# Attention row maxima moved to their own four-slot buffer, with maximum and exponential work issued ahead of the branch merge

A Trainium2 kernel in raw Bass, reviewed for correctness before it was run.

## The reference

~~~python
import math
import jax, jax.numpy as jnp
from jax import lax
import numpy as np
D_MODEL = 1024
BATCH = 1
SEQ = 1024
DEPTH = 1
DEC_BATCH = 8
DEC_SEQ = 1
PAST_LEN = 2048
PAGE_SIZE = 128
HEAD_DIM = 64
MIX_WIDTH = D_MODEL
N_HEADS_A = MIX_WIDTH // 2 // HEAD_DIM
N_HEADS_B = MIX_WIDTH // 2 // HEAD_DIM
N_KV_B = N_HEADS_B // 4
GQA_GROUP = N_HEADS_B // N_KV_B
A_PATTERNS = ((128, 1), (512, 4), (2048, 16))
A_WINDOW_MAX = 2048
B_WINDOW = 128
BLK = 128
D_FF = 2816
NUM_BUCKETS = 32
MAX_DISTANCE = 2048
N_HEADS_TOTAL = N_HEADS_A + N_HEADS_B
ALPHA = (2 * DEPTH) ** 0.25
BETA = (8 * DEPTH) ** -0.25
LN_EPS = 1e-5
NEG = -1e30
SCALE = HEAD_DIM ** -0.5
PROJ_COLS = 3 * N_HEADS_A * HEAD_DIM + N_HEADS_B * HEAD_DIM + 2 * N_KV_B * HEAD_DIM
kernel_name = "hymba_dilated_swa_sink_macaron_deepnorm_step"
def t5_bucket(n):
    max_exact = NUM_BUCKETS // 2
    nf = jnp.maximum(n, 1).astype(jnp.float32)
    large = max_exact + (jnp.log(nf / max_exact) / math.log(MAX_DISTANCE / max_exact)
                         * (NUM_BUCKETS - max_exact)).astype(jnp.int32)
    return jnp.where(n < max_exact, n, jnp.minimum(large, NUM_BUCKETS - 1))
def layer_norm(x, g, b):
    xf = x.astype(jnp.float32)
    mu = jnp.mean(xf, -1, keepdims=True)
    var = jnp.mean(jnp.square(xf - mu), -1, keepdims=True)
    return ((xf - mu) * lax.rsqrt(var + LN_EPS) * g + b).astype(x.dtype)
def swiglu(h, wg, wu, wd):
    return (jax.nn.silu(h @ wg) * (h @ wu)) @ wd
def softmax_parts(s, sink):
    m = jnp.max(s, -1, keepdims=True)
    if sink is not None:
        m = jnp.maximum(m, sink)
    p = jnp.exp(s - m)
    den = jnp.sum(p, -1, keepdims=True)
    if sink is not None:
        den = den + jnp.exp(sink - m)
    return p, den, m
def banded_attn(q, k, v, bias_heads, step, win_units, sink):
    N, L, Hk, G, hd = q.shape
    nb = L // BLK
    qb = q.reshape(N, nb, BLK, Hk, G, hd)
    kb = k.reshape(N, nb, BLK, Hk, hd)
    vb = v.reshape(N, nb, BLK, Hk, hd)
    pad = ((0, 0), (1, 0), (0, 0), (0, 0), (0, 0))
    kk = jnp.concatenate([jnp.pad(kb, pad)[:, :-1], kb], axis=2)
    vv = jnp.concatenate([jnp.pad(vb, pad)[:, :-1], vb], axis=2)
    dist = jnp.arange(BLK)[:, None] + BLK - jnp.arange(2 * BLK)[None, :]
    valid = (dist >= 0) & (dist <= win_units)
    bias = bias_heads[t5_bucket(jnp.maximum(dist, 0) * step)].astype(jnp.float32)
    bias = jnp.where(valid[..., None], bias, NEG)
    bias = bias.transpose(2, 0, 1).reshape(Hk, G, BLK, 2 * BLK)
    first = (jnp.arange(nb)[:, None] == 0) & (jnp.arange(2 * BLK)[None, :] < BLK)
    s = jnp.einsum('nbqhgd,nbkhd->nbhgqk', qb, kk).astype(jnp.float32) * SCALE + bias
    s = jnp.where(first[None, :, None, None, None, :], NEG, s)
    sink_b = None if sink is None else sink.astype(jnp.float32).reshape(1, 1, Hk, G, 1, 1)
    p, den, m = softmax_parts(s, sink_b)
    o = jnp.einsum('nbhgqk,nbkhd->nbqhgd', p, vv.astype(jnp.float32))
    o = o / den[..., 0].transpose(0, 1, 4, 2, 3)[..., None]
    lse = (m + jnp.log(den))[..., 0].transpose(0, 1, 4, 2, 3)
    return o.reshape(N, L, Hk, G, hd), lse.reshape(N, L, Hk, G)
def gathered_attn(q, kfull, vfull, base, bias_heads, step, win_units, sink):
    N, T, Hk, G, hd = q.shape
    i = jnp.arange(win_units + 1)
    idx = base + jnp.arange(T)[:, None] - step * i[None, :]
    valid = idx >= 0
    idxc = jnp.maximum(idx, 0)
    kg = kfull[:, idxc]
    vg = vfull[:, idxc]
    bias = bias_heads[t5_bucket(i * step)].astype(jnp.float32).T.reshape(Hk, G, win_units + 1)
    s = jnp.einsum('nthgd,ntkhd->nthgk', q, kg).astype(jnp.float32) * SCALE + bias
    s = jnp.where(valid[None, :, None, None, :], s, NEG)
    sink_b = None if sink is None else sink.astype(jnp.float32).reshape(1, 1, Hk, G, 1)
    p, den, m = softmax_parts(s, sink_b)
    o = jnp.einsum('nthgk,ntkhd->nthgd', p, vg.astype(jnp.float32)) / den
    return o, (m + jnp.log(den))[..., 0]
def split_proj(h, w_in):
    na = N_HEADS_A * HEAD_DIM
    nq = N_HEADS_B * HEAD_DIM
    nkv = N_KV_B * HEAD_DIM
    pre = h.shape[:-1]
    proj = h @ w_in
    qa, ka, va, qb, kb, vb = jnp.split(proj, [na, 2 * na, 3 * na, 3 * na + nq, 3 * na + nq + nkv], axis=-1)
    return (qa.reshape(*pre, N_HEADS_A, HEAD_DIM), ka.reshape(*pre, N_HEADS_A, HEAD_DIM),
            va.reshape(*pre, N_HEADS_A, HEAD_DIM), qb.reshape(*pre, N_KV_B, GQA_GROUP, HEAD_DIM),
            kb.reshape(*pre, N_KV_B, HEAD_DIM), vb.reshape(*pre, N_KV_B, HEAD_DIM))
def merge_branches(outs, lses):
    w = jax.nn.softmax(jnp.stack(lses), axis=0)
    return jnp.einsum('rbsh,rbshd->bshd', w, jnp.stack(outs))
def mixer_prompt(h, w_in, w_out, sinks, rel_bias):
    Bn, S, _ = h.shape
    qa, ka, va, qb, kb, vb = split_proj(h, w_in)
    outs, lses = [], []
    for window, dil in A_PATTERNS:
        L = S // dil
        Lp = -(-L // BLK) * BLK
        def to_res(t):
            t = t.reshape(Bn, L, dil, N_HEADS_A, HEAD_DIM).transpose(0, 2, 1, 3, 4)
            t = t.reshape(Bn * dil, L, N_HEADS_A, HEAD_DIM)
            return jnp.pad(t, ((0, 0), (0, Lp - L), (0, 0), (0, 0)))
        o, lse = banded_attn(to_res(qa)[:, :, :, None, :], to_res(ka), to_res(va),
                             rel_bias[:, :N_HEADS_A], dil, window // dil, None)
        o = o[:, :L, :, 0].reshape(Bn, dil, L, N_HEADS_A, HEAD_DIM).transpose(0, 2, 1, 3, 4)
        lse = lse[:, :L, :, 0].reshape(Bn, dil, L, N_HEADS_A).transpose(0, 2, 1, 3)
        outs.append(o.reshape(Bn, S, N_HEADS_A, HEAD_DIM))
        lses.append(lse.reshape(Bn, S, N_HEADS_A))
    oa = merge_branches(outs, lses)
    ob, _ = banded_attn(qb, kb, vb, rel_bias[:, N_HEADS_A:], 1, B_WINDOW, sinks)
    mixed = jnp.concatenate([oa.reshape(Bn, S, -1), ob.reshape(Bn, S, -1)], -1).astype(h.dtype)
    ra = min(A_WINDOW_MAX, S)
    rb = min(B_WINDOW, S)
    return mixed @ w_out, ka[:, S - ra:], va[:, S - ra:], kb[:, S - rb:], vb[:, S - rb:]
def mixer_sample(h, ca_k, ca_v, cb_k, cb_v, w_in, w_out, sinks, rel_bias):
    Bn, T, _ = h.shape
    qa, ka, va, qb, kb, vb = split_proj(h, w_in)
    kfa = jnp.concatenate([ca_k, ka.astype(ca_k.dtype)], 1)
    vfa = jnp.concatenate([ca_v, va.astype(ca_v.dtype)], 1)
    outs, lses = [], []
    for window, dil in A_PATTERNS:
        o, lse = gathered_attn(qa[:, :, :, None, :], kfa, vfa, ca_k.shape[1],
                               rel_bias[:, :N_HEADS_A], dil, window // dil, None)
        outs.append(o[:, :, :, 0])
        lses.append(lse[:, :, :, 0])
    oa = merge_branches(outs, lses)
    kfb = jnp.concatenate([cb_k, kb.astype(cb_k.dtype)], 1)
    vfb = jnp.concatenate([cb_v, vb.astype(cb_v.dtype)], 1)
    ob, _ = gathered_attn(qb, kfb, vfb, cb_k.shape[1], rel_bias[:, N_HEADS_A:], 1, B_WINDOW, sinks)
    mixed = jnp.concatenate([oa.reshape(Bn, T, -1), ob.reshape(Bn, T, -1)], -1).astype(h.dtype)
    return mixed @ w_out, ka, va, kb, vb
def trunk(x, c, mixer, w_ada, b_ada, ffn1_wg, ffn1_wu, ffn1_wd, ffn2_wg, ffn2_wu, ffn2_wd, ln_g, ln_b):
    ak, av, bk, bv = [], [], [], []
    for l in range(DEPTH):
        mod = (jax.nn.silu(c) @ w_ada[l] + b_ada[l]).reshape(c.shape[0], 9, 1, D_MODEL)
        h = x * (1 + mod[:, 1]) + mod[:, 0]
        x = layer_norm(ALPHA * x + 0.5 * mod[:, 2] * swiglu(h, ffn1_wg[l], ffn1_wu[l], ffn1_wd[l]),
                       ln_g[l, 0], ln_b[l, 0])
        h = x * (1 + mod[:, 4]) + mod[:, 3]
        out, k_a, v_a, k_b, v_b = mixer(l, h)
        x = layer_norm(ALPHA * x + mod[:, 5] * out, ln_g[l, 1], ln_b[l, 1])
        h = x * (1 + mod[:, 7]) + mod[:, 6]
        x = layer_norm(ALPHA * x + 0.5 * mod[:, 8] * swiglu(h, ffn2_wg[l], ffn2_wu[l], ffn2_wd[l]),
                       ln_g[l, 2], ln_b[l, 2])
        ak.append(k_a); av.append(v_a); bk.append(k_b); bv.append(v_b)
    return x, jnp.stack(ak), jnp.stack(av), jnp.stack(bk), jnp.stack(bv)
def setup_inputs(seed: int = 0) -> dict:
    key = jax.random.key(seed)
    ks = jax.random.split(key, 24)
    def nrm(k, shape, s):
        return jax.random.normal(k, shape, jnp.float32) * s
    a_rows = min(A_WINDOW_MAX, PAST_LEN)
    b_rows = min(B_WINDOW, PAST_LEN)
    na = N_HEADS_A * HEAD_DIM
    nq = N_HEADS_B * HEAD_DIM
    nkv = N_KV_B * HEAD_DIM
    col_scale = jnp.concatenate([jnp.ones((2 * na,), jnp.float32), jnp.full((na,), BETA, jnp.float32),
                                 jnp.ones((nq + nkv,), jnp.float32), jnp.full((nkv,), BETA, jnp.float32)])
    return {
        "x_prompt": nrm(ks[0], (BATCH, SEQ, D_MODEL), 1.0),
        "x_sample": nrm(ks[1], (DEC_BATCH, DEC_SEQ, D_MODEL), 1.0),
        "cache_a_k": nrm(ks[2], (DEPTH, DEC_BATCH, a_rows, N_HEADS_A, HEAD_DIM), 1.0),
        "cache_a_v": nrm(ks[3], (DEPTH, DEC_BATCH, a_rows, N_HEADS_A, HEAD_DIM), BETA),
        "cache_b_k": nrm(ks[4], (DEPTH, DEC_BATCH, b_rows, N_KV_B, HEAD_DIM), 1.0),
        "cache_b_v": nrm(ks[5], (DEPTH, DEC_BATCH, b_rows, N_KV_B, HEAD_DIM), BETA),
        "c_prompt": nrm(ks[6], (BATCH, D_MODEL), 1.0),
        "c_sample": nrm(ks[7], (DEC_BATCH, D_MODEL), 1.0),
        "rel_bias": nrm(ks[8], (NUM_BUCKETS, N_HEADS_TOTAL), 0.5),
        "w_ada": nrm(ks[9], (DEPTH, D_MODEL, 9 * D_MODEL), 0.5 * D_MODEL ** -0.5),
        "b_ada": nrm(ks[10], (DEPTH, 9 * D_MODEL), 0.02),
        "ffn1_wg": nrm(ks[11], (DEPTH, D_MODEL, D_FF), D_MODEL ** -0.5),
        "ffn1_wu": nrm(ks[12], (DEPTH, D_MODEL, D_FF), D_MODEL ** -0.5),
        "ffn1_wd": nrm(ks[13], (DEPTH, D_FF, D_MODEL), BETA * D_FF ** -0.5),
        "w_in": nrm(ks[14], (DEPTH, D_MODEL, PROJ_COLS), D_MODEL ** -0.5) * col_scale,
        "w_out": nrm(ks[15], (DEPTH, MIX_WIDTH, D_MODEL), BETA * MIX_WIDTH ** -0.5),
        "sinks": nrm(ks[16], (DEPTH, N_HEADS_B), 0.5),
        "ffn2_wg": nrm(ks[17], (DEPTH, D_MODEL, D_FF), D_MODEL ** -0.5),
        "ffn2_wu": nrm(ks[18], (DEPTH, D_MODEL, D_FF), D_MODEL ** -0.5),
        "ffn2_wd": nrm(ks[19], (DEPTH, D_FF, D_MODEL), BETA * D_FF ** -0.5),
        "ln_g": 1.0 + nrm(ks[20], (DEPTH, 3, D_MODEL), 0.05),
        "ln_b": nrm(ks[21], (DEPTH, 3, D_MODEL), 0.05),
    }
def reference(x_prompt, x_sample, cache_a_k, cache_a_v, cache_b_k, cache_b_v, c_prompt, c_sample,
              rel_bias, w_ada, b_ada, ffn1_wg, ffn1_wu, ffn1_wd, w_in, w_out, sinks,
              ffn2_wg, ffn2_wu, ffn2_wd, ln_g, ln_b):
    def mix_p(l, h):
        return mixer_prompt(h, w_in[l], w_out[l], sinks[l], rel_bias)
    def mix_s(l, h):
        return mixer_sample(h, cache_a_k[l], cache_a_v[l], cache_b_k[l], cache_b_v[l],
                            w_in[l], w_out[l], sinks[l], rel_bias)
    y_prompt, pak, pav, pbk, pbv = trunk(x_prompt, c_prompt, mix_p, w_ada, b_ada, ffn1_wg, ffn1_wu, ffn1_wd,
                                         ffn2_wg, ffn2_wu, ffn2_wd, ln_g, ln_b)
    y_sample, sak, sav, sbk, sbv = trunk(x_sample, c_sample, mix_s, w_ada, b_ada, ffn1_wg, ffn1_wu, ffn1_wd,
                                         ffn2_wg, ffn2_wu, ffn2_wd, ln_g, ln_b)
    return (y_prompt, y_sample, pak, pav, pbk, pbv, sak, sav, sbk, sbv)
_drawn_inputs = setup_inputs
def setup_inputs(seed=0):
    import zlib
    import numpy as np
    out = dict(_drawn_inputs(seed))
    spreads = {}
    factors = {'cache_a_k': 8.0,
     'cache_a_v': 7.274,
     'cache_b_k': 7.281,
     'cache_b_v': 5.932,
     'rel_bias': 8.0,
     'sinks': 64.0}
    for name, (base, spread) in spreads.items():
        noise = np.random.default_rng([zlib.crc32(name.encode()), seed]).standard_normal(out[name].shape)
        drawn = base * np.exp(spread * noise) if base else spread * noise
        out[name] = __import__('jax').numpy.asarray(drawn.astype(out[name].dtype))
    for name, factor in factors.items():
        out[name] = (out[name] * factor).astype(out[name].dtype)
    return out
~~~

## The kernel before

This version passed the check below.

Parts that the change does not touch are left out, as marked.

~~~python
import math
from contextlib import ExitStack
import numpy as np
import concourse.bass as bass
from concourse import mybir
P = 128
D = 1024
KT = D // P
TP = 1024
NS = 8
T = TP + NS
TB = TP // P
NG = 3
TG = T // NG
PG = TG - NS
FF = 2816
FT = FF // P
CH = FT // 2
HD = 64
NH = 8
PT = 18
TQA, TKA, TVA, TQB, TKB, TVB = 0, 4, 8, 12, 16, 17
MODS = 9
MT = MODS * KT
NC1 = 1 + NS
ALPHA = 2.0 ** 0.25
EPS = 1e-5
NEG = -1e30
UNIT_D = NG * KT
F32 = mybir.dt.float32
F32R = mybir.dt.float32r
ALU = mybir.AluOpType
ACT = mybir.ActivationFunctionType
AXX = mybir.AxisListType.X
# ... lines 35 to 49 left out
OUTPUTS = [("y_prompt", (1, TP, D)), ("y_sample", (NS, 1, D)),
# ... lines 51 to 60 left out
EXT = 3 * P
STEPS_OF = (1, 4, 16, 1)
# ... lines 63 to 75 left out
def build(nc, io):
    ctx = ExitStack()
    with ctx:
        arena = Arena(nc)
        def sem(name):
            return ctx.enter_context(nc.semaphore(name))
        def dram(name, shape):
            return nc.dram_tensor(name, shape, F32, kind="Internal").ap()
        off = 0
        Y = arena.at("Y", [P, KT, T], F32, off); off += 4 * KT * T
        HOFF = off
        Hhi = arena.at("Hhi", [P, KT, T], F32R, off); off += 4 * KT * T
        Hlo = arena.at("Hlo", [P, KT, T], F32R, off); off += 4 * KT * T
        WOFF = off
# ... lines 90 to 97 left out
        RAW = []
# ... lines 99 to 113 left out
        BIG = off
        projT = arena.at("projT", [P, PT, T], F32, BIG)
        PROJ_END = BIG + up32(4 * PT * T)
        SIL, GF = [], []
# ... lines 118 to 127 left out
        LNOFF = off
        ADA = []
# ... lines 130 to 133 left out
        SQ = arena.at("SQ", [P, KT, TG], F32, o); o += 4 * KT * TG
        HF = arena.at("HF", [P, KT, TG], F32, o); o += 4 * KT * TG
        SUM = arena.at("SUM", [P, TG], F32, o); o += up32(4 * TG)
        RSTD = arena.at("RSTD", [P, TG], F32, o); o += up32(4 * TG)
        XTOK = arena.at("XTOK", [P, TB, D], F32, HOFF)
        XSMP = arena.at("XSMP", [NS, D], F32, HOFF + 4 * TB * D)
        VROW = arena.at("VROW", [MT + 6 * KT, P], F32, HOFF + 4 * TB * D + 4 * D)
        CROW = arena.at("CROW", [NC1 * KT, P], F32, HOFF + 4 * TB * D + 4 * D + 4 * P)
        OUTT = [arena.at(f"OUTT{i}", [P, D], F32, HOFF + 4 * D * i) for i in range(4)]
        OUTS = arena.at("OUTS", [NS, D], F32, HOFF + 16 * D)
        psum = ctx.enter_context(nc.psum_tensor("psum", [P, 8, 512], F32))
        bank = [psum[:, i, :] for i in range(8)]
        MISC = 7
# ... lines 147 to 180 left out
        W = {"ffn1": ffn[1].w, "proj": Stream("proj"), "wout": Stream("wout"), "ffn2": ffn[2].w}
        PIECES = {"ffn1": 6 * CH, "proj": PT, "wout": KT, "ffn2": 6 * CH}
# ... lines 183 to 188 left out
        ORDER = ["ffn1", "proj", "wout", "ffn2"]
# ... lines 190 to 213 left out
        H_READY = {"ffn1": init, "proj": ln[1], "ffn2": ln[2]}
        block = ctx.enter_context(nc.Block())
        def fetch(sp, phase, src, q, raw, use):
            sp.wait_ge(W[phase].ready, q + 1)
            sp.dma_start(RAW[raw][:, :, :], src).then_inc(raw_in[raw], 16)
        def split_hi(act, phase, slot, raw, use):
            act.wait_ge(raw_in[raw], use * 16 + 16 * (RAW_BEFORE[phase][raw] + 1))
            act.activation(Whi[slot][:, :, :], RAW[raw][:, :, :], ACT.Copy).then_inc(W[phase].hi, 1)
        def split_lo(pool, phase, slot, raw, q):
            pool.wait_ge(W[phase].hi, q + 1)
            pool.tensor_tensor(Wlo[slot][:, :, :], RAW[raw][:, :, :], Whi[slot][:, :, :].bitcast(F32),
# ... lines 225 to 289 left out
        def ffn_dve(dve, x, c, ada=None):
            for u in range(6):
                dve.wait_ge(x.silu_done, 6 * c + u + 1)
                dve.wait_ge(x.g_ready, 6 * c + u + 1)
                dve.tensor_tensor(GF[u % 2][:, :], SIL[u % 2][:, :], bank[2 * (u % 2) + 1][:, 0:TG],
                                  ALU.mult).then_inc(x.gf_done, 1)
            if ada is not None:
                ada_dve(dve, ada)
            for g in range(NG):
                for d in range(KT):
# ... lines 300 to 308 left out
                    last.then_inc(x.y_evac, 1)
                if ada is not None and g == 0:
                    ada_turn_dve(dve, ada)
        def ffn_pool(pool, x, c, more):
            for u in range(6):
                j, g = u // 3, u % 3
                pool.wait_ge(x.g_hi, 6 * c + u + 1)
                pool.tensor_tensor(Glo[j][:, group(g)], GF[u % 2][:, :], Ghi[j][:, group(g)].bitcast(F32),
                                   ALU.subtract).then_inc(x.g_ready, 1)
                if more and u == 2:
                    for s in (0, 1):
                        ffn_split_lo(pool, x, c + 1, s)
# ... lines 321 to 323 left out
        ADA_FIRST = 4
        ADA_ALL = MT // 6
# ... lines 326 to 347 left out
        def ada_turn_dve(dve, m):
            dve.wait_ge(ada_turned, m + 1)
            for j in range(2):
                bias = vecT[:, bass.ds(6 * m + j, 3, step=2)].unsqueeze(2).to_broadcast([P, 3, NC1])
                last = dve.tensor_tensor(modT[:, bass.ds(6 * m + j, 3, step=2), :],
                                         bank[MISC][:, 96 * j:96 * j + 96].rearrange("p (i n) -> p i n", n=32)[:, :, 0:NC1],
# ... lines 354 to 361 left out
        def prep(dve, shift, scale, norm, last_norm=False):
            def step(ins):
                prep_steps[0] += 1
                ins.then_inc(mod_prep, 1)
                dve.wait_ge(mod_prep, prep_steps[0])
            if scale is not None:
                step(dve.tensor_scalar(A9[:, :, :], mod(scale), 1.0, None, ALU.add))
            if norm is None:
# ... lines 370 to 373 left out
            g, b = lnv("g", norm), lnv("b", norm)
            if scale is not None:
                step(dve.tensor_tensor(B9[:, :, :], A9[:, :, :], b.unsqueeze(2).to_broadcast([P, KT, NC1]), ALU.mult))
                step(dve.tensor_tensor(B9[:, :, :], B9[:, :, :], mod(shift), ALU.add))
                step(dve.tensor_tensor(A9[:, :, :], A9[:, :, :], g.unsqueeze(2).to_broadcast([P, KT, NC1]), ALU.mult))
            a = 1.0 if last_norm else ALPHA
            step(dve.tensor_scalar(yv[:, 0, :], g, a, None, ALU.mult))
# ... lines 381 to 393 left out
        def norm_dve(dve, n, g):
# ... lines 395 to 398 left out
            if n.norm:
                step("sum", dve.tensor_reduce(SUM[:, :], y.rearrange("p k t -> p t k"), AXX, ALU.add))
                dve.wait_ge(n.pe, n.n_pe[(g, "mean")])
                mean = bank[MISC][:, 0:TG].unsqueeze(1).to_broadcast([P, KT, TG])
                step("center", dve.tensor_tensor(y, y, mean, ALU.subtract))
                dve.wait_ge(n.act, n.n_act[(g, "square")])
                step("sumsq", dve.tensor_reduce(SUM[:, :], SQ[:, :, :].rearrange("p k t -> p t k"), AXX, ALU.add))
                dve.wait_ge(n.act, n.n_act[(g, "std")])
                step("recip", dve.reciprocal(RSTD[:, :], RSTD[:, :]))
                rstd = RSTD[:, :].unsqueeze(1).to_broadcast([P, KT, TG])
                step("scale", dve.tensor_tensor(y, y, rstd, ALU.mult))
            if n.mod:
# ... lines 411 to 444 left out
        def pair_split_hi(act, phase, done, i, j):
            if done is not None:
                act.wait_ge(done, NG * (2 * i + j) - NG)
            split_hi(act, phase, j, j, i)
        def pair_pe(pe, phase, done, evac, i, h_numbers=None, h_sem=None):
            for j in range(2):
                pe.wait_ge(W[phase].ready, 2 * i + j + 3)
                for g in range(NG):
                    if h_sem is not None:
                        pe.wait_ge(h_sem, h_numbers[g])
                    u = NG * j + g
# ... lines 456 to 489 left out
        SCALE = HD ** -0.5
        bias_rows = [dram(f"bias_rows{k}", (P, NH * EXT)) for k in range(4)]
        o = HOFF + 4 * TB * D + 4 * D + 8 * P
        BST = [arena.at(f"BST{i}", [P, NH, EXT], F32, o + 4 * NH * EXT * i) for i in range(2)]
        assert o + 8 * NH * EXT <= HOFF + 8 * KT * T
        HOT = arena.at("HOT", [33, 4, EXT], F32, BIG)
        REL = arena.at("REL", [33, 2 * NH], F32, BIG + 4 * 4 * EXT)
        RELX = arena.at("RELX", [33, 2 * NH, P], F32, BIG + 4 * 4 * EXT + 64)
        rel_in, rel_x, bias_mm, bias_ev, one_set = (sem(x) for x in ("rel_in", "rel_x", "bias_mm", "bias_ev", "one_set"))
        bias_st = [sem(f"bias_st{i}") for i in range(2)]
        AUG = HD + 1
        RW = NH * AUG + NH
        MAXO = NH * AUG
        o = HOFF
        VT = arena.at("VT", [P, TB, 10, AUG], F32, o); o += 4 * TB * 10 * AUG
        V4 = arena.at("V4", [P, TB, NH, AUG], F32, o); o += 4 * TB * NH * AUG
        V16 = arena.at("V16", [P, TB, NH, AUG], F32, o); o += 4 * TB * NH * AUG
        qS = []
        for i in range(2):
            qS.append(arena.at(f"qS{i}", [P, 4, P], F32, o)); o += 4 * 4 * P
        REC = []
        for i in range(2):
            REC.append(arena.at(f"REC{i}", [P, RW], F32, o)); o += up32(4 * RW)
        small = arena.at("small", [P, 8, 3 * NH], F32, o); o += 4 * 8 * 3 * NH
        parts = arena.at("parts", [P, 2], F32, o); o += 32
        sinkb = arena.at("sinkb", [P, NH], F32, o); o += 4 * NH
        assert o <= HOFF + 8 * KT * T, o - HOFF - 8 * KT * T
        SS = [arena.at(f"SS{i}", [P, 4, 2 * P], F32, WOFF + 4096 * i) for i in range(2)]
        PTB = [arena.at(f"PTB{i}", [P, 4, 2, P], F32, WOFF + 8192 + 4096 * i) for i in range(2)]
        o = BIG + 4 * T * TVA
        BIASB = arena.at("BIASB", [P, NH, 2 * P], F32, o)
        BIAS1 = arena.at("BIAS1", [P, NH, 2 * P], F32, o + 8192)
        MIX = arena.at("MIX", [P, D], F32, BIG + 4 * T * TVB)
        o = PROJ_END
        BIAS4 = arena.at("BIAS4", [P, NH, 2 * P], F32, o); o += 8192
        BIAS16 = arena.at("BIAS16", [P, NH, P], F32, o); o += 4096
        kB2 = arena.at("kB2", [P, TP], F32, o); o += 4096
        MR = arena.at("MR", [P, 3, RW], F32, WOFF + 16384)
        KST = [arena.at(f"KST{i}", [P, 10 * HD], F32, PROJ_END + 2560 * i) for i in range(4)]
        RS = arena.at("RS", [NS, PT * P], F32, WOFF)
        assert 3 * RW * 4 <= 3 * wbytes and 4 * NS * 0 + 4 * PT * P <= 16384
        scr16, scr4 = dram("scr16", (TP, RW)), dram("scr4", (TP, RW))
        q_rows = dram("q_rows", (NS, D))
        new_rows = dram("new_rows", (2, NS * NH))
        akp = io["ak_prompt"][0, 0].rearrange("t h d -> t (h d)")
        avp = io["av_prompt"][0, 0].rearrange("t h d -> t (h d)")
# ... lines 536 to 539 left out
        q_staged, qk_done, max_done, sub_done, exp_done = (sem(x) for x in (
            "q_staged", "qk_done", "max_done", "sub_done", "exp_done"))
        t_done, t_evac, pv_done, o_evac = sem("t_done"), sem("t_evac"), sem("pv_done"), sem("o_evac")
        rec_stored = [sem(f"rec_stored{i}") for i in range(2)]
        branch_in, merge_step, merge_exp = sem("branch_in"), sem("merge_step"), sem("merge_exp")
        parts_set, max_begun = sem("parts_set"), sem("max_begun")
        mix_split_hi, mix_split, ones_set = sem("mix_split_hi"), sem("mix_split"), sem("ones_set")
        MIX_READY = [1, 2, 3]
        class Half:
            H = {"L": 2, "M": 4, "N": 4}
            COUNT = {"L": 8, "M": 4, "N": 8}
            BASE = {"L": 0, "M": 16, "N": 32}
            NEXT = {"L": "M", "M": "N"}
            BEFORE = {"M": "L", "N": "M"}
            def __init__(self, phase, i, l, even=None, half_i=None):
                self.phase, self.i, self.l = phase, i, l
                self.even = i % 2 == 0 if even is None else even
                self.half_i = i // 2 if half_i is None else half_i
            def step(self, n):
                h = self.H[self.phase]
                di, l = (self.l + n) // h, (self.l + n) % h
                i = self.i + di
                if isinstance(i, int) and i >= self.COUNT[self.phase]:
                    if self.phase == "N":
                        return None
                    return Half(self.NEXT[self.phase], 0, 0).step((i - self.COUNT[self.phase]) * h + l)
                if isinstance(i, int) and i < 0:
                    if self.phase == "L":
                        return None
                    b = self.BEFORE[self.phase]
                    return Half(b, self.COUNT[b] - 1, self.H[b] - 1).step(i * h + l + 1)
                if isinstance(i, int):
                    return Half(self.phase, i, l)
                even = self.even == (di % 2 == 0)
                half_i = self.half_i + (di // 2 if self.even else (di + 1) // 2)
                return Half(self.phase, i, l, even, half_i)
            @property
            def x(self):
                return self.BASE[self.phase] + self.H[self.phase] * self.i + self.l
            @property
            def y(self):
                if self.phase != "N" or (isinstance(self.i, int) and self.i == 0):
                    return self.x
                return 36 + 5 * (self.i - 1) + self.l + (self.l >= 2)
            @property
            def hh(self):
                return self.l % 2
            @property
            def parity(self):
                return self.l % 2
            @property
            def is_b(self):
                return self.phase == "N" and self.l < 2
            @property
            def blocks(self):
                if self.phase == "L":
                    return 1
                if self.phase == "M":
                    return 1 + self.l // 2
                return 1 if isinstance(self.i, int) and self.i == 0 else 2
            def columns(self, tile, keys):
                nb = self.blocks if keys else 1
# ... lines 602 to 605 left out
                    first = b + 1 - nb
                    return tile.rearrange("p (j r) -> p r j", r=4)[:, bass.ds(self.i, 1), first * P:(first + nb) * P]
                return tile[:, bass.ds((self.i + 1 - nb) * P, nb * P)]
            def bias(self, h):
                n = self.blocks * P
                if self.phase == "L":
                    return BIAS16[:, h, :]
                table = BIAS4 if self.phase == "M" else BIASB if self.is_b else BIAS1
                return table[:, h, 2 * P - n:2 * P]
            def values(self, h, kb):
                if self.phase == "L":
                    return V16[:, bass.ds(self.i, 1), h, :]
                if self.phase == "M":
                    return V4[:, bass.ds(2 * self.i + self.l // 2 + 1 - self.blocks + kb, 1), h, :]
                return VT[:, bass.ds(self.i + 1 - self.blocks + kb, 1), 8 + h // 4 if self.is_b else h, :]
            @property
            def record(self):
                if self.phase == "N" and not self.is_b:
                    return MR[:, 0, :]
                return REC[self.unit_parity][:, :]
            @property
            def unit_parity(self):
                if self.phase == "M":
                    return self.l // 2
                return 0 if self.even else 1
        def drive(eng, body, phase):
            n, h = Half.COUNT[phase], Half.H[phase]
            edge = 1 if phase == "M" else 2
            def block_of(i, even=None, half_i=None):
                for l in range(h):
                    body(Half(phase, i, l, even, half_i))
            for i in range(edge):
                block_of(i)
            if phase == "M":
                with eng.Fori(edge, n - edge) as i:
                    block_of(i, True, i)
            else:
                with eng.Fori(0, (n - 2 * edge) // 2) as ii:
                    block_of(2 * ii + edge, True, ii + 1)
                    block_of(2 * ii + edge + 1, False, ii + 1)
            for i in range(n - edge, n):
                block_of(i)
        def stage_q(pool, hf):
            if hf is None:
                return
            pool.wait_ge(qk_done, hf.x + 1)
            tile = (TQB if hf.is_b else TQA) + 2 * hf.hh
            mask = parts[:, :].unsqueeze(2).unsqueeze(3)
            for t in range(2):
                src = hf.columns(projT[:, tile + t, 0:TP], False)
                if hf.phase != "L":
                    src = src if hf.phase == "M" else src.rearrange("p (r j) -> p r j", r=1)
                r, n = src.shape[1:]
                last = pool.tensor_tensor(qS[hf.parity][:, 2 * t:2 * t + 2, :].rearrange("p o (r j) -> p o r j", r=r),
                                          src.unsqueeze(1).to_broadcast([P, 2, r, n]),
                                          mask.to_broadcast([P, 2, r, n]), ALU.mult)
            last.then_inc(q_staged, 1)
        def scores_pe(pe, hf):
            if hf is None:
                return
            pe.wait_ge(q_staged, hf.x + 1)
            pe.wait_ge(max_done, hf.x + 1)
            n = hf.blocks * P
            for j in range(4):
                h = 4 * hf.hh + j
                if hf.is_b:
                    keys = projT[:, TKB, 0:TP] if h % 2 == h // 4 else kB2[:, :]
                else:
                    keys = projT[:, TKA + h // 2, 0:TP]
                last = pe.matmul(bank[2 * hf.parity + j % 2][:, (j // 2) * 2 * P:(j // 2) * 2 * P + n],
                                 qS[hf.parity][:, j, :], hf.columns(keys, True),
                                 start=True, stop=True)
            last.then_inc(qk_done, 1)
        def max_dve(dve, hf):
            if hf is None:
                return
            dve.wait_ge(qk_done, hf.x + 3)
            if hf.step(-2) is not None:
                dve.wait_ge(t_done, hf.step(-2).y + 3)
            if hf.hh == 0:
                if hf.phase == "L":
                    if not (isinstance(hf.i, int) and hf.i < 2):
                        dve.wait_ge(rec_stored[hf.unit_parity], 32 * hf.half_i)
                elif hf.phase == "M":
                    dve.wait_ge(rec_stored[hf.unit_parity], 128 + 16 * hf.i)
                elif isinstance(hf.i, int) and hf.i < 2 and hf.is_b:
                    dve.wait_ge(rec_stored[hf.unit_parity], 192)
            n = hf.blocks * P
            dve.sem_inc(max_begun, 1)
            for j in range(4):
                h = 4 * hf.hh + j
                last = dve.tensor_tensor_reduce(
                    SS[hf.parity][:, j, 0:n],
                    bank[2 * hf.parity + j % 2][:, (j // 2) * 2 * P:(j // 2) * 2 * P + n], hf.bias(h),
                    SCALE, sinkb[:, h:h + 1] if hf.is_b else -3.0e38, ALU.add, ALU.max,
                    hf.record[:, MAXO + h:MAXO + h + 1])
            last.then_inc(max_done, 1)
        def sub_pool(pool, hf):
            if hf is None:
                return
            pool.wait_ge(max_done, hf.x + 3)
            n = hf.blocks * P
            s = SS[hf.parity][:, :, 0:n]
            m = hf.record[:, MAXO + 4 * hf.hh:MAXO + 4 * hf.hh + 4].unsqueeze(2).to_broadcast([P, 4, n])
            pool.tensor_tensor(s, s, m, ALU.subtract).then_inc(sub_done, 1)
        def exp_act(act, hf):
            if hf is None:
                return
            act.wait_ge(sub_done, hf.x + 1)
            s = SS[hf.parity][:, :, 0:hf.blocks * P]
            act.activation(s, s, ACT.Exp).then_inc(exp_done, 1)
        def turn_pe(pe, hf):
            pe.wait_ge(exp_done, hf.x + 1)
            pe.wait_ge(t_evac, hf.y + 1)
            for j in range(4):
                for kb in range(hf.blocks):
                    c = (j % 2) * 2 * P + kb * P
                    last = pe.transpose(bank[4 + j // 2][:, c:c + P], SS[hf.parity][:, j, kb * P:(kb + 1) * P],
                                        ident[:, :])
            last.then_inc(t_done, 1)
        def turn_act(act, hf):
            act.wait_ge(t_done, hf.y + 3)
            act.wait_ge(pv_done, hf.x + 1)
            nb = hf.blocks
            src = psum[:, 4:6, :].rearrange("p a (j k q) -> p (a j) k q", j=2, k=2)[:, :, 0:nb, :]
            act.activation(PTB[hf.parity][:, :, 0:nb, :], src, ACT.Copy).then_inc(t_evac, 1)
        def values_pe(pe, hf):
            if hf is None:
                return
            pe.wait_ge(t_evac, hf.y + 2)
            pe.wait_ge(o_evac, hf.x + 1)
            nb = hf.blocks
            for j in range(4):
                for kb in range(nb):
                    last = pe.matmul(bank[6 + hf.parity][:, j * AUG:(j + 1) * AUG], PTB[hf.parity][:, j, kb, :],
                                     hf.values(4 * hf.hh + j, kb), start=(kb == 0), stop=(kb == nb - 1))
            last.then_inc(pv_done, 1)
        def values_dve(dve, hf):
            if hf is None:
                return
            dve.wait_ge(pv_done, hf.x + 3)
            c = 4 * hf.hh * AUG
            dve.tensor_copy(hf.record[:, c:c + 4 * AUG], bank[6 + hf.parity][:, 0:4 * AUG]).then_inc(o_evac, 1)
        STEPS_B, STEPS_A = 4, 9
        def merge_at(b, what, n):
            return (STEPS_A + STEPS_B) * b + (STEPS_B if what == "a" else 0) + n
        def mix_y(b):
            return 71 if isinstance(b, int) and b == TB - 1 else 36 + 5 * b + 2
        def small_of(n, w):
            return small[:, n, 0:w]
        def merge_b_dve(dve, hf):
            b, rec = hf.i, hf.record
            recs = rec[:, 0:MAXO].rearrange("p (h a) -> p h a", a=AUG)
            n = [0]
            def step(ins):
                n[0] += 1
                ins.then_inc(merge_step, 1)
                dve.wait_ge(merge_step, merge_at(b, "b", n[0]))
            dve.wait_ge(o_evac, hf.x + 3)
            step(dve.tensor_tensor(small_of(0, NH), sinkb[:, :], rec[:, MAXO:MAXO + NH], ALU.subtract))
            dve.wait_ge(merge_exp, 2 * b + 1)
            step(dve.tensor_tensor(small_of(2, NH), small_of(1, NH), recs[:, :, HD], ALU.add))
            step(dve.reciprocal(small_of(3, NH), small_of(2, NH)))
            if not (isinstance(b, int) and b == 0):
                dve.wait_ge(t_done, mix_y(b - 1) + 3)
            step(dve.tensor_tensor(MIX[:, NH * HD:].rearrange("p (h a) -> p h a", a=HD), recs[:, :, 0:HD],
                                   small_of(3, NH).unsqueeze(2).to_broadcast([P, NH, HD]), ALU.mult))
        def merge_a_dve(dve, hf):
            b = hf.i
            outs = MR[:, :, 0:MAXO].rearrange("p s (h a) -> p s h a", a=AUG)
            maxima = MR[:, :, MAXO:MAXO + NH]
            n = [0]
            def step(ins):
# ... lines 779 to 781 left out
            def three(i):
                return small[:, i, :].rearrange("p (s h) -> p s h", s=3)
            dve.wait_ge(o_evac, hf.x + 3)
            dve.wait_ge(branch_in, 32 * b + 32)
            step(dve.tensor_reduce(small_of(4, NH), maxima.rearrange("p s h -> p h s"), AXX, ALU.max))
            step(dve.tensor_tensor(three(5), maxima, small_of(4, NH).unsqueeze(1).to_broadcast([P, 3, NH]),
                                   ALU.subtract))
            dve.wait_ge(merge_exp, 2 * b + 2)
            step(dve.tensor_tensor(three(7), three(6), outs[:, :, :, HD], ALU.mult))
            step(dve.tensor_reduce(small_of(4, NH), three(7).rearrange("p s h -> p h s"), AXX, ALU.add))
            step(dve.reciprocal(small_of(4, NH), small_of(4, NH)))
            step(dve.tensor_tensor(three(7), three(6), small_of(4, NH).unsqueeze(1).to_broadcast([P, 3, NH]),
                                   ALU.mult))
            for s in range(3):
                last = dve.tensor_tensor(outs[:, s, :, 0:HD], outs[:, s, :, 0:HD],
                                         small[:, 7, s * NH:(s + 1) * NH].unsqueeze(2).to_broadcast([P, NH, HD]),
                                         ALU.mult)
            step(last)
# ... lines 800 to 802 left out
        def merge_exp_act(act, hf):
            if hf.is_b:
                act.wait_ge(merge_step, merge_at(hf.i, "b", 1))
                act.activation(small_of(1, NH), small_of(0, NH), ACT.Exp).then_inc(merge_exp, 1)
# ... lines 807 to 815 left out
            last.then_inc(t_done, 1)
        def mix_act(act, b):
            act.wait_ge(t_done, mix_y(b) + 3)
            for half, tile in enumerate((TQA, TQB)):
                last = act.activation(projT[:, tile:tile + 4, bass.ds(b * P, P)],
                                      bank[4 + half].rearrange("p (t q) -> p t q", q=P), ACT.Copy)
            last.then_inc(t_evac, 1)
        def mix_due(hf):
            return hf.phase == "N" and hf.l == 2 and not (isinstance(hf.i, int) and hf.i == 0)
        def merge_due(hf):
            return hf is not None and hf.phase == "N" and hf.l % 2 == 1
        def attn_pe(pe, hf):
            if mix_due(hf):
                mix_pe(pe, hf.i - 1)
            scores_pe(pe, hf.step(2))
            turn_pe(pe, hf)
            values_pe(pe, hf.step(-1))
        def attn_act(act, hf):
            if mix_due(hf):
                mix_act(act, hf.i - 1)
            turn_act(act, hf)
            if merge_due(hf.step(-1)):
                merge_exp_act(act, hf.step(-1))
            exp_act(act, hf.step(2))
        def attn_dve(dve, hf):
            before = hf.step(-1)
            values_dve(dve, before)
            if merge_due(before):
                (merge_b_dve if before.is_b else merge_a_dve)(dve, before)
            max_dve(dve, hf.step(2))
        def attn_pool(pool, hf):
            stage_q(pool, hf.step(3))
            sub_pool(pool, hf.step(2))
        LAST = Half("N", TB - 1, 3)
        def attn_sp(sp, hf):
            if hf.phase == "N":
                if hf.l == 0:
                    if not (isinstance(hf.i, int) and hf.i == 0):
                        sp.wait_ge(merge_step, merge_at(hf.i - 1, "a", STEPS_A))
                    for s, scr in ((1, scr4), (2, scr16)):
                        sp.dma_start(MR[:, s, :], scr[bass.ds(hf.i * P, P), :]).then_inc(branch_in, 16)
                return
            if hf.hh == 1:
                sp.wait_ge(o_evac, hf.x + 3)
                if hf.phase == "L":
                    rows = scr16.rearrange("(j r) c -> r j c", r=16)
                    for rr in range(2):
                        sp.dma_start(rows[bass.ds(2 * hf.i + rr, 1), :, :],
                                     REC[hf.unit_parity][HD * rr:HD * rr + HD, :]).then_inc(
                                         rec_stored[hf.unit_parity], 16)
                else:
                    rows = scr4.rearrange("(b p r) c -> r b p c", r=4, p=P)
                    sp.dma_start(rows[bass.ds(hf.i, 1), hf.l // 2, :, :], REC[hf.l // 2][:, :]).then_inc(
                        rec_stored[hf.l // 2], 16)
        def kv_pe(pe):
            for b in range(TB):
# ... lines 872 to 898 left out
        def tables_sp(sp):
# ... lines 900 to 920 left out
            for half in range(2):
                sp.dma_start(kB2[HD * half:HD * half + HD, :],
                             projT[HD * (1 - half):HD * (1 - half) + HD, TKB, 0:TP]).then_inc(b_in, 16)
        o = HOFF + 4 * TB * 10 * AUG
        KC = 3 * NH * HD + 2 * HD
        SK = [arena.at(f"SK{i}", [P, KC], F32, o + 4 * KC * i) for i in range(2)]
        o += 8 * KC
        QBC = [arena.at(f"QBC{i}", [P, D], F32, o + 4 * D * i) for i in range(2)]
        o += 8 * D
        PRD = arena.at("PRD", [P, 4, NH, HD], F32, o); o += 4 * 4 * NH * HD
        ROWS = NS * NH
        o = BIG + 4 * T * TVA
        sT = arena.at("sT", [P, 4, NS, NH], F32, o); o += 4 * 4 * ROWS
        SR = arena.at("SR", [ROWS, 4, P + 1], F32, o); o += up32(16 * (P + 1))
        SBIAS = arena.at("SBIAS", [ROWS, 4, P + 1], F32, o); o += up32(16 * (P + 1))
        SV1 = arena.at("SV1", [ROWS, 64], F32, o); o += 256
        NEW = arena.at("NEW", [NS, 2, NH, HD], F32, o); o += 4 * 2 * NH * HD
        SNEWT = arena.at("SNEWT", [NS, 2, NH], F32, o); o += 4 * 2 * NH
        o = PROJ_END
        PZ = arena.at("PZ", [P, NS, 4, ROWS], F32, o); o += 4 * NS * 4 * ROWS
        PN = arena.at("PN", [NS, 2, ROWS], F32, o); o += 8 * ROWS
        MA = arena.at("MA", [ROWS, NH, HD], F32, o); o += 4 * NH * HD
        MB = arena.at("MB", [ROWS, NH, HD], F32, o); o += 4 * NH * HD
        o = BIG + 4 * T * TVB
        OBG = arena.at("OBG", [ROWS, 2, HD], F32, o)
        OBS = arena.at("OBS", [ROWS, HD], F32, o + 512)
        DN = arena.at("DN", [ROWS, 2, NS], F32, o + 768)
        who = arena.at("who", [ROWS, NS + NH + 2], F32, o + 832)
        MAX_, NEGM, DEN, RDEN, PNEW, SNEW = (slice(2 * i, 2 * i + 2) for i in (0, 1, 2, 3, 4, 7))
# ... lines 950 to 956 left out
        def cache_rows(name, n, step):
            rows = io[name][0, n].rearrange("(p s) h d -> p s (h d)", s=step)
            return rows[rows.shape[0] - P:, 0, :]
        def samp_load(sp, what, n, slot, signal):
            for s, step in enumerate((1, 4, 16)):
                sp.dma_start(SK[slot][:, s * 512:(s + 1) * 512], cache_rows(f"cache_a_{what}", n, step)).then_inc(signal, 16)
            sp.dma_start(SK[slot][:, 1536:], cache_rows(f"cache_b_{what}", n, 1)).then_inc(signal, 16)
        def samp_sp(sp):
            sp.wait_ge(samp_dve, 1)
# ... lines 966 to 976 left out
            for n in range(NS):
                slot = n % 2
                if n >= 2:
                    sp.wait_ge(prd_done, n - 1)
                samp_load(sp, "k", n, slot, samp_in[slot])
                sp.dma_start(QBC[slot][:, :], bass.AP(q_rows.tensor, n * D, [[0, P], [1, D]])).then_inc(samp_in[slot], 16)
            sp.wait_ge(new_out, 16)
            for a in range(2):
                sp.dma_start(SV1[:, 14 + a:15 + a], bass.AP(new_rows.tensor, a * ROWS, [[1, ROWS], [1, 1]])).then_inc(new_in, 16)
            for n in range(NS):
                slot = n % 2
                if n < 2:
                    sp.wait_ge(prd_done, NS - 1 + slot)
                else:
                    sp.wait_ge(sampv_done, n - 1)
                samp_load(sp, "v", n, slot, sampv_in[slot])
        def samp_prod_pool(pool):
            for n in range(NS):
                slot = n % 2
                pool.wait_ge(samp_in[slot], 80 * (n // 2 + 1))
                if n:
                    pool.wait_ge(red_done, n)
                q = QBC[slot][:, 0:512].unsqueeze(1).to_broadcast([P, 3, 512])
                pool.tensor_tensor(PRD[:, 0:3, :, :].rearrange("p s h d -> p s (h d)"),
                                   SK[slot][:, 0:1536].rearrange("p (s c) -> p s c", s=3), q, ALU.mult)
                k = SK[slot][:, 1536:].rearrange("p (g d) -> p g d", g=2)
                for g in range(2):
                    last = pool.tensor_tensor(PRD[:, 3, 4 * g:4 * g + 4, :],
                                              QBC[slot][:, 512 + 256 * g:768 + 256 * g].rearrange("p (h d) -> p h d", h=4),
                                              k[:, g:g + 1, :].to_broadcast([P, 4, HD]), ALU.mult)
                last.then_inc(prd_done, 1)
        def samp_rows_pe(pe):
# ... lines 1009 to 1011 left out
        def samp_pe_run(pe):
# ... lines 1013 to 1024 left out
            for n in range(NS):
                slot = n % 2
                pe.wait_ge(sampv_in[slot], 64 * (n // 2 + 1))
                for s in range(3):
                    pe.matmul(oa, PZ[:, n, s, :], SK[slot][:, s * 512:(s + 1) * 512], start=(n == 0 and s == 0), stop=False)
                pe.matmul(ob, PZ[:, n, 3, :], SK[slot][:, 1536:], start=(n == 0), stop=False).then_inc(sampv_done, 1)
            pe.matmul(oa, PN[:, 0, :], RS[:, TVA * P:(TVA + 4) * P], start=False, stop=True)
            pe.matmul(ob, PN[:, 1, :], RS[:, TVB * P:(TVB + 1) * P], start=False, stop=True).then_inc(samp_pe, 1)
# ... lines 1033 to 1040 left out
        def samp_dve_run(dve):
# ... lines 1042 to 1051 left out
            for g in range(2):
                last = dve.tensor_tensor(NEW[:, 1, 4 * g:4 * g + 4, :], heads[:, 24 + 4 * g:28 + 4 * g, :],
                                         heads[:, 32 + g:33 + g, :].to_broadcast([NS, 4, HD]), ALU.mult)
            step("new_mul", last)
            step("new", dve.tensor_reduce(SNEWT[:, :, :], NEW[:, :, :, :], AXX, ALU.add))
# ... lines 1057 to 1067 left out
            dve.wait_ge(new_in, 32)
            dve.tensor_tensor(SR[:, 0:3, P:], SBIAS[:, 0:3, P:], SV1[:, 14:15].unsqueeze(1).to_broadcast([ROWS, 3, 1]), ALU.add)
            step("newc", dve.tensor_tensor(SR[:, 3, P:], SBIAS[:, 3, P:], SV1[:, 15:16], ALU.add))
            step("max_a", dve.tensor_reduce(SV1[:, 0:1], SR[:, 0:3, :].rearrange("p s k -> p (s k)"), AXX, ALU.max))
# ... lines 1072 to 1121 left out
        def _(sp):
            VA = VROW
# ... lines 1124 to 1153 left out
            for phase in "LMN":
                if phase == "N":
                    for i in range(2):
                        sp.wait_ge(rec_stored[i], 192)
                drive(sp, lambda hf: attn_sp(sp, hf), phase)
            sp.wait_ge(merge_step, merge_at(TB - 1, "a", STEPS_A))
# ... lines 1160 to 1230 left out
        XU = TB // 4 * KT
# ... lines 1232 to 1291 left out
        def _(dve):
# ... lines 1293 to 1304 left out
            dve.wait_ge(rel_in, 32)
            dve.tensor_copy(RELX[:, :, :], REL[:, :].unsqueeze(2).to_broadcast([33, 2 * NH, P])).then_inc(rel_x, 1)
            for n in range(4 * NH):
                k, h = n // NH, n % NH
# ... lines 1309 to 1451 left out
def kernel(**inputs):
# ... lines 1453 to 1458 left out
    for name, a in list(inputs.items()) + list(constants().items()):
        a = _np.ascontiguousarray(a)
        arrays[f"in_{name}"] = a
        io[name] = nc.dram_tensor(f"in_{name}", a.shape, _mybir.dt.from_np(a.dtype), kind="ExternalInput").ap()
    for name, shape in OUTPUTS:
        io[name] = nc.dram_tensor(f"out_{name}", shape, _mybir.dt.float32, kind="ExternalOutput").ap()
# ... lines 1465 to 1468 left out
~~~

## The change

The score maximum of each half is written to a small rotating buffer `MAXR` instead of directly into the half's record. The maxima step therefore no longer has to wait until the record's previous contents have been stored. `values_dve` copies the four maxima into the record together with the values, and it now carries the `rec_stored` waits. With that dependence gone, the Vector engine runs `max_dve` for the half two ahead before the merge. ScalarE likewise runs that half's `exp_act` before the merge's exponential, so the long merge chain leaves the critical path of the next scores.

~~~diff
--- before.py
+++ after.py
@@ -510,8 +510,9 @@
         REC = []
         for i in range(2):
             REC.append(arena.at(f"REC{i}", [P, RW], F32, o)); o += up32(4 * RW)
         small = arena.at("small", [P, 8, 3 * NH], F32, o); o += 4 * 8 * 3 * NH
+        MAXR = arena.at("MAXR", [P, 4, 4], F32, o); o += 64
         parts = arena.at("parts", [P, 2], F32, o); o += 32
         sinkb = arena.at("sinkb", [P, NH], F32, o); o += 4 * NH
         assert o <= HOFF + 8 * KT * T, o - HOFF - 8 * KT * T
         SS = [arena.at(f"SS{i}", [P, 4, 2 * P], F32, WOFF + 4096 * i) for i in range(2)]
@@ -623,8 +624,12 @@
                 if self.phase == "N" and not self.is_b:
                     return MR[:, 0, :]
                 return REC[self.unit_parity][:, :]
             @property
+            def maxima(self):
+                slot = self.l if self.H[self.phase] == 4 else self.l + (0 if self.even else 2)
+                return MAXR[:, slot, :]
+            @property
             def unit_parity(self):
                 if self.phase == "M":
                     return self.l // 2
                 return 0 if self.even else 1
@@ -681,33 +686,25 @@
                 return
             dve.wait_ge(qk_done, hf.x + 3)
             if hf.step(-2) is not None:
                 dve.wait_ge(t_done, hf.step(-2).y + 3)
-            if hf.hh == 0:
-                if hf.phase == "L":
-                    if not (isinstance(hf.i, int) and hf.i < 2):
-                        dve.wait_ge(rec_stored[hf.unit_parity], 32 * hf.half_i)
-                elif hf.phase == "M":
-                    dve.wait_ge(rec_stored[hf.unit_parity], 128 + 16 * hf.i)
-                elif isinstance(hf.i, int) and hf.i < 2 and hf.is_b:
-                    dve.wait_ge(rec_stored[hf.unit_parity], 192)
             n = hf.blocks * P
             dve.sem_inc(max_begun, 1)
             for j in range(4):
                 h = 4 * hf.hh + j
                 last = dve.tensor_tensor_reduce(
                     SS[hf.parity][:, j, 0:n],
                     bank[2 * hf.parity + j % 2][:, (j // 2) * 2 * P:(j // 2) * 2 * P + n], hf.bias(h),
                     SCALE, sinkb[:, h:h + 1] if hf.is_b else -3.0e38, ALU.add, ALU.max,
-                    hf.record[:, MAXO + h:MAXO + h + 1])
+                    hf.maxima[:, j:j + 1])
             last.then_inc(max_done, 1)
         def sub_pool(pool, hf):
             if hf is None:
                 return
             pool.wait_ge(max_done, hf.x + 3)
             n = hf.blocks * P
             s = SS[hf.parity][:, :, 0:n]
-            m = hf.record[:, MAXO + 4 * hf.hh:MAXO + 4 * hf.hh + 4].unsqueeze(2).to_broadcast([P, 4, n])
+            m = hf.maxima.unsqueeze(2).to_broadcast([P, 4, n])
             pool.tensor_tensor(s, s, m, ALU.subtract).then_inc(sub_done, 1)
         def exp_act(act, hf):
             if hf is None:
                 return
@@ -742,11 +739,21 @@
             last.then_inc(pv_done, 1)
         def values_dve(dve, hf):
             if hf is None:
                 return
+            if hf.hh == 0:
+                if hf.phase == "L":
+                    if not (isinstance(hf.i, int) and hf.i < 2):
+                        dve.wait_ge(rec_stored[hf.unit_parity], 32 * hf.half_i)
+                elif hf.phase == "M":
+                    dve.wait_ge(rec_stored[hf.unit_parity], 128 + 16 * hf.i)
+                elif isinstance(hf.i, int) and hf.i < 2 and hf.is_b:
+                    dve.wait_ge(rec_stored[hf.unit_parity], 192)
             dve.wait_ge(pv_done, hf.x + 3)
             c = 4 * hf.hh * AUG
-            dve.tensor_copy(hf.record[:, c:c + 4 * AUG], bank[6 + hf.parity][:, 0:4 * AUG]).then_inc(o_evac, 1)
+            m = MAXO + 4 * hf.hh
+            dve.tensor_copy(hf.record[:, c:c + 4 * AUG], bank[6 + hf.parity][:, 0:4 * AUG])
+            dve.tensor_copy(hf.record[:, m:m + 4], hf.maxima).then_inc(o_evac, 1)
         STEPS_B, STEPS_A = 4, 9
         def merge_at(b, what, n):
             return (STEPS_A + STEPS_B) * b + (STEPS_B if what == "a" else 0) + n
         def mix_y(b):
@@ -833,17 +840,17 @@
         def attn_act(act, hf):
             if mix_due(hf):
                 mix_act(act, hf.i - 1)
             turn_act(act, hf)
+            exp_act(act, hf.step(2))
             if merge_due(hf.step(-1)):
                 merge_exp_act(act, hf.step(-1))
-            exp_act(act, hf.step(2))
         def attn_dve(dve, hf):
             before = hf.step(-1)
             values_dve(dve, before)
+            max_dve(dve, hf.step(2))
             if merge_due(before):
                 (merge_b_dve if before.is_b else merge_a_dve)(dve, before)
-            max_dve(dve, hf.step(2))
         def attn_pool(pool, hf):
             stage_q(pool, hf.step(3))
             sub_pool(pool, hf.step(2))
         LAST = Half("N", TB - 1, 3)
~~~

## The check

The check is the build for the chip, then a run in the instruction-level simulator with its race detector on. The run must end, and the outputs must be finite and agree with the reference within bounds. The ways it can end:

A. it passes
B. a data race: two accesses to the same memory (SBUF, PSUM or DRAM) that nothing orders, a PSUM bank conflict among them
C. a semaphore race: a wait that different increments can meet, or an increment or clear that is not ordered with a wait and can change what the wait sees
D. deadlock or hang: instructions wait on each other for ever, whether the build finds the cycle, the simulator stops, or the run times out
E. NaN or inf turns up in an output or on the way
F. wrong values: finite, but they differ from the reference by more than the check allows
G. a read of memory that was never written or still holds another tile's data, or an access out of bounds
H. the build refuses the kernel: no space, an operand or instruction that the hardware rules do not allow, or a check of the builder such as low-precision accumulation
I. the chip stops the program with an error

## The review, before the run

**Slot rotation.** `slot` is `self.l` in M and N, and `l + (0 if even else 2)` in L. The bases are 0, 16 and 32, so the slot is always x mod 4, also across L→M and M→N. `step(2)` from a symbolic L half flips `even`, so the loop trips agree. Half h is written at trip h-2, read by `sub_pool` at trip h-2 and by `values_dve` at trip h+1. The next writer is half h+4 at trip h+2. Four slots are exactly enough.

**MAXR, Vector write to Pool read.** `sub_pool` waits `max_done >= hf.x + 3`, raised by the last of the four reductions. For slot reuse, `max_dve(h+2)` waits `t_done` of h. That follows exp(h), which follows sub(h), so max(h+4) cannot overtake Pool's read.

**MAXR, Vector write to Vector read.** The copy needs more than program order, and it has it. `pv_done` of h follows t_evac, t_done, exp_done, sub_done and max_done of h. This closes the same-engine read-after-write hazard described in the Trainium skill's VectorE page.

**MAXR, Vector read to Vector write.** This is the place that deserves the least trust. The copy in `values_dve(h)` raises `o_evac`, but nothing the Vector engine waits on before max(h+4) implies that increment. `values_pe(h+2)` is the PE wait that would show it, and it runs one trip later. Only in-order issue separates the read from the overwrite, with max(h+3) and values(h+1) between them. A strict FIFO engine reads the earlier operand first, so this should be accepted. A detector that demanded a semaphore here would report it.

**Records.** The `rec_stored` waits now precede the first record write of each pair.
- L: two stores per unit give 32, and the wait is `32 * half_i`. Unit 2 waits 32.
- M: four L units per parity give 128, plus 16 per earlier trip.
- N: the first two B units wait 128 + 4·16 = 192.
- Each threshold equals everything issued so far on that semaphore. Further stores need the later `o_evac`, so no other increment can meet a wait early.
- `step(-1)` reaches a half with `hh == 0` only from the same unit, so the symbolic `i` and `half_i` are right.

**Two copies, one increment.** `o_evac` hangs on the second copy, still one per half. The first copy completes earlier on the same engine, as with the reductions in `max_dve`. SP's store, the merge waits (`hf.x + 3`) and PE's reuse of banks 6 and 7 remain covered. All eight maximum columns are written before a store or merge reads them.

**MR row 0.** Formerly max of (i, 2) wrote `MR[:, 0, MAXO…]`, so it had to follow merge_a(i-1). Now the write is in values(i, 2), three trips after that merge, whose steps each wait. Putting max first is therefore legal.

**Deadlock.** The Vector engine runs values(h-1), max(h+2), merge(h-1). ScalarE runs turn(h), exp(h+2), merge_exp(h-1). exp(h+2) needs sub and max of h+2, both now ahead of the merge. The merge needs merge_exp, which needs only a merge step and exp(h+2). Both engines changed order together, so no cycle appears. At (b, 2), max needs PE's mix, scores and turn. That mix needs merge_a(b-1), which was issued at (b, 0). The tail is fine because `step(2)` gives None.

**Space.** Offsets from HOFF: `small` ends at 63168, `MAXR` at 63232, `sinkb` at 63296, against a limit of 66048. BST ends at 62464 and PRD at 50496, so neither overlaps the shifted tiles.

**Shapes and numerics.** `MAXR[:, slot, :]` is [P, 4], the reduction output is [P, 1], and the broadcast is unchanged. The fp32 copy keeps the value. PSUM use does not change, since the merge touches no bank.

**Not visible.** No wait on `max_begun` is shown. Its increment can only come earlier than before, so a deadlock from it is unlikely. A consumer using it as proof of a finished merge or store would lose that proof.

Chances: A 74%, B 14%, C 3%, D 4%, E 1%, F 2%, G 1%, H 1%, I 0%.
Forecast: A.

## The result

The version failed with a data race.

~~~text
RaceCondition: Single-core race (core 0)
WRITE(MAXR_118) without proper synchronization with prior op READ(MAXR_118) which is DVE instruction #709, but this WRITE is only synchronized with DVE instructions through #707.
Prior Instruction I-3531 : DVE TensorCopy out=[dt.float32@REC0_115_set+520:[[528, 128], [1, 4]]] in=[dt.float32@MAXR_118_set:[[16, 128], [1, 4]]]  update:S[o_evac]++1
Current Instruction I-3545 : DVE TENSOR_TENSOR_REDUCE_ADD_MAX out=[dt.float32@SS0_121_set:[[1024, 128], [1, 128]], dt.float32@MAXR_118_set:[[16, 128], [1, 1]]] in=[dt.float32@psum_set:[[4096, 128], [1, 128]], dt.float32@BIAS16_129_set:[[1024, 128], [1, 128]], -300000000000000000000000000000000000000, 0.125] isa_opcode=174 verify=True op_name=TENSOR_TENSOR_REDUCE_ADD_MAX rd1_en=True subdim=0 shape=CustomDveShape.TTSS imm2=0.0 row=1 perf_max=0 stateful=False 
~~~

## The repair

A later version passed the same check. Against the failing version:

~~~diff
--- before.py
+++ after.py
@@ -681,18 +681,20 @@
                                  qS[hf.parity][:, j, :], hf.columns(keys, True),
                                  start=True, stop=True)
             last.then_inc(qk_done, 1)
         def max_dve(dve, hf):
             if hf is None:
                 return
             dve.wait_ge(qk_done, hf.x + 3)
             if hf.step(-2) is not None:
                 dve.wait_ge(t_done, hf.step(-2).y + 3)
+            if hf.step(-4) is not None:
+                dve.wait_ge(o_evac, hf.step(-4).x + 3)
             n = hf.blocks * P
             dve.sem_inc(max_begun, 1)
             for j in range(4):
                 h = 4 * hf.hh + j
                 last = dve.tensor_tensor_reduce(
                     SS[hf.parity][:, j, 0:n],
                     bank[2 * hf.parity + j % 2][:, (j // 2) * 2 * P:(j // 2) * 2 * P + n], hf.bias(h),
                     SCALE, sinkb[:, h:h + 1] if hf.is_b else -3.0e38, ALU.add, ALU.max,
                     hf.maxima[:, j:j + 1])
~~~

## Why

**The pair.** Both instructions use slot 0 of `MAXR`. The reader is the second copy in `values_dve`, `dve.tensor_copy(hf.record[:, m:m + 4], hf.maxima).then_inc(o_evac, 1)`. Its output is `REC0_115_set+520`, and MAXO = 8 · 65 = 520, so it belongs to a half with `hh == 0` in an even unit. The writer is a first reduction (j = 0, h = 0) of `max_dve`. It has `BIAS16_129_set` and 128 columns, so it is in phase L. The nearest such pair is half x and half x+4, and the first in the run is half 0 and half 4.

**The order of issue.** `attn_dve` runs `values_dve(x)` at trip x+1 and `max_dve(x+4)` at trip x+2. After the copy, with waits counted as instructions:

- `max_dve(x+3)`: two waits, the `sem_inc`, four reductions, making 7.
- `values_dve(x+1)`: one wait (its `hh` is 1, so there is no `rec_stored` wait) and two copies, making 10.
- `max_dve(x+4)`: two waits and the `sem_inc`, making 13. Its first reduction is number 14.

I-3531 plus 14 is I-3545, as printed. This fits a distance of exactly four halves.

**What the writer's waits prove.** For half 4, `qk_done >= 7` stands for `scores_pe(4)`, which waited `max_done >= 5`, that is, half 2's maxima. The wait `t_done(...) >= hf.step(-2).y + 3` stands for the turn of half 2, which again follows its maxima. The wait before `values_dve(1)` is on `pv_done` of half 1, and `values_pe(1)` asked only for `o_evac >= 2`, below half 0's count of 3. So the newest Vector work known complete is the last reduction of half 2. In Vector order, `values_dve(0)` follows it directly with two copies. This matches the message, if its # numbers leave out the `pv_done` wait: synchronized through #707, with the read at #709.

No other wait helps. `values_pe(2)` does wait `o_evac >= 3`, but it runs at trip 3. The `rec_stored` wait for unit 2 stands in `values_dve(4)`, at trip 5. In the earlier version the maxima went into the record, and `max_dve` itself held that `rec_stored` wait, which follows the store and so `o_evac`. The change moved that wait away and gave the new buffer none for reuse.

**The repair.** `dve.wait_ge(o_evac, hf.step(-4).x + 3)` in `max_dve` makes the writer wait for the increment on that very copy: for half 4, `o_evac >= 3`. The `None` test skips the first four halves, which have no earlier user of the slot. The copy is issued one trip earlier, so the wait cannot block on later Vector work. These two lines are the whole repair. They supply a real completion edge and do not merely hide the access, and the version with them passed.

**Not part of it.** Issuing `max_dve` before the merge and `exp_act` before the merge exponential did not cause the reported pair, since L has no merge. In N from block 1 on, the old position of the merge, with its wait on `o_evac`, would have covered even halves; odd halves there follow such a wait in either order. The repair leaves the new order in place.

**Not settled.** The message does not say which trip it came from. That it is half 0 and half 4 rests on the code's order. The priming by 2 of `o_evac`, `max_done` and the other counters waited on with `+ 3` is inferred from those waits.

## On a chip

Harm on a chip is unlikely but no run here shows it: the Trainium skill's tensor-engine page gives the Vector queue as strict FIFO, and between the copy and the overwriting reduction the code issues two copies and four other reductions. The stale-data measurements on the skill's VectorE page concern a read after a write, not this write after a read, so the objection is probably the checker's alone.

## The review in hindsight

The review found the exact place and missed the outcome. It wrote that nothing the Vector engine waits on before max(h+4) implies the `o_evac` increment, and that `values_pe(h+2)` comes one trip later. Both hold for the reported pair; in N the merge's own wait on `o_evac` does cover odd halves. The step that went wrong is: "A strict FIFO engine reads the earlier operand first, so this should be accepted." It took in-order issue as enough for the detector, without any line to support that, and forecast A with B at 14%.

The review's own previous item held the neighbouring write-then-read to a stricter standard, saying it "needs more than program order". The kernel around it does the same: `step` in `prep` and in `merge_b_dve` raises a semaphore and makes the same engine wait for it. The removed `rec_stored` waits in `max_dve` were also a completion wait before the maximum columns were overwritten. The new buffer had no counterpart in `max_dve`, and that could be read from the change and the waits printed with the kernel.

"Four slots are exactly enough" went too far: four were enough for the order of issue, but not for what the waits prove.

## What to carry to other kernels

When data moves to a rotating buffer, write down for each slot the reader's completion increment and the wait before the next write that implies it, also when reader and writer are on one engine. This race detector reported a write after a read on the Vector engine although a strict FIFO queue and several instructions lay between. A slot count that fits the order of issue is not proof: follow the semaphores and see which instruction is the newest known complete. When a wait is moved together with one buffer, ask what else it ordered at its old place.
